# A change to a kernel

A Trainium2 kernel in raw Bass. Each change is traced through the code before it is run; then its result is given, and at the end why.

## The inputs

From the reference program:

~~~python
D_MODEL = 1024
BATCH = 1
SEQ = 256
DEPTH = 2
DEC_BATCH = 1
DEC_SEQ = 1024
PAST_LEN = 512
GRID_W = 64
DN_DK = 128
DN_DV = 128
DN_HEADS = (D_MODEL // 2) // DN_DV
DN_WIDTH = DN_HEADS * DN_DV
DN_CHUNK = 64
CONV_W = 3
SC_GROUPS = 4
SC_WIDTH = D_MODEL // 4
FO_GROUPS = 4
FO_GROUP_W = (D_MODEL // 4) // FO_GROUPS
FO_WIDTH = FO_GROUPS * FO_GROUP_W
D_MIX = DN_WIDTH + SC_WIDTH + FO_WIDTH
IN_SPLITS = (3 * DN_WIDTH, DN_WIDTH, DN_HEADS, DN_HEADS, DN_HEADS, DN_HEADS,
             SC_WIDTH, SC_WIDTH, SC_WIDTH, FO_WIDTH)
D_IN = sum(IN_SPLITS)
N_EXPERTS = 16
EC_CAPACITY = 2
D_EXPERT = 1024
N_MOD = 6
RMS_EPS = 1e-6
POS_BASE = 10000.0
kernel_name = 'hybrid_deltanet_conv_fourier_ec_diffusion_step'
_drawn_inputs = setup_inputs
def setup_inputs(seed: int = 0) -> dict:
    key = jax.random.key(seed)
    ks = jax.random.split(key, 24)
    f32 = jnp.float32
    nrm = lambda k, shape, s: jax.random.normal(k, shape, f32) * s
    dt = jnp.exp(jax.random.uniform(ks[11], (DEPTH, 2, DN_HEADS), f32,
                                    minval=math.log(1e-3), maxval=math.log(1e-1)))
    return {
        'x_prompt': nrm(ks[0], (BATCH, SEQ, D_MODEL), 1.0),
        'x_sample': nrm(ks[1], (DEC_BATCH, DEC_SEQ, D_MODEL), 1.0),
        'state_delta': nrm(ks[2], (DEC_BATCH, DEPTH, 2, DN_HEADS, DN_DK, DN_DV), DN_DK ** -0.5),
        'c': nrm(ks[3], (DEC_BATCH, D_MODEL), 1.0),
        'c_ctx': nrm(ks[4], (D_MODEL,), 1.0),
        'w_ada': nrm(ks[5], (DEPTH, D_MODEL, N_MOD * D_MODEL), 0.5 * D_MODEL ** -0.5),
        'b_ada': nrm(ks[6], (DEPTH, N_MOD * D_MODEL), 0.02),
        'norm1_w': 1.0 + nrm(ks[7], (DEPTH, D_MODEL), 0.02),
        'norm2_w': 1.0 + nrm(ks[8], (DEPTH, D_MODEL), 0.02),
        'w_in': nrm(ks[9], (DEPTH, D_MODEL, D_IN), D_MODEL ** -0.5),
        'dn_conv_w': nrm(ks[10], (DEPTH, CONV_W, 3 * DN_WIDTH), CONV_W ** -0.5),
        'dn_a_log': jnp.log(jax.random.uniform(ks[12], (DEPTH, 2, DN_HEADS), f32, minval=1.0, maxval=16.0)),
        'dn_dt_bias': jnp.log(jnp.expm1(dt)),
        'dn_norm_w': 1.0 + nrm(ks[13], (DEPTH, DN_DV), 0.02),
        'sc_conv_w': nrm(ks[14], (DEPTH, CONV_W, SC_WIDTH), CONV_W ** -0.5),
        'w_out': nrm(ks[15], (DEPTH, D_MIX, D_MODEL), D_MIX ** -0.5),
        'w_router': nrm(ks[16], (DEPTH, D_MODEL, N_EXPERTS), D_MODEL ** -0.5),
        'w_gate': nrm(ks[17], (DEPTH, N_EXPERTS, D_MODEL, D_EXPERT), D_MODEL ** -0.5),
        'w_up': nrm(ks[18], (DEPTH, N_EXPERTS, D_MODEL, D_EXPERT), D_MODEL ** -0.5),
        'w_down': nrm(ks[19], (DEPTH, N_EXPERTS, D_EXPERT, D_MODEL), D_EXPERT ** -0.5),
        'final_norm_w': 1.0 + nrm(ks[20], (D_MODEL,), 0.02),
    }
def setup_inputs(seed=0):
    import zlib
    import numpy as np
    out = dict(_drawn_inputs(seed))
    spreads = {}
    factors = {'state_delta': 5.7, 'norm2_w': 6.567, 'dn_norm_w': 8.0, 'final_norm_w': 2.945}
    for name, (base, spread) in spreads.items():
        noise = np.random.default_rng([zlib.crc32(name.encode()), seed]).standard_normal(out[name].shape)
        drawn = base * np.exp(spread * noise) if base else spread * noise
        out[name] = jnp.asarray(drawn.astype(out[name].dtype))
    for name, factor in factors.items():
        out[name] = (out[name] * factor).astype(out[name].dtype)
    return out
~~~

## The kernel

This version passes the check below. Parts that the changes do not touch are left out, as marked.

~~~python
from contextlib import ExitStack
import concourse.bass as bass
from concourse import mybir
F32 = mybir.dt.float32
BF16 = mybir.dt.bfloat16
U32 = mybir.dt.uint32
I32 = mybir.dt.int32
ALU = mybir.AluOpType
ACT = mybir.ActivationFunctionType
AX = mybir.AxisListType
ds = bass.ds
P = 128
D = 1024
KT = D // P
DEPTH = 2
LAT, CTX = 1024, 256
LT, CT = LAT // P, CTX // P
T = LT + CT
N = T * P
# ... lines 20 to 23 left out
EXPERTS = 16
CAPL, CAPC = 2 * LAT // EXPERTS, 2 * CTX // EXPERTS
CAP = CAPL + CAPC
LEVELS = [1, 2, 4, 8, 16, 32, 64]
EPS = 1e-6
BANK = 512
R_ADA, R_N1, R_N2, R_DNC, R_SCC, R_DNN = 0, 48, 56, 64, 100, 106
ROWS = 107
SH1, SC1, G1, SH2, SC2, G2 = 0, 8, 16, 24, 32, 40
Q_G, Q_NB, Q_B, Q_GC, Q_EG, Q_KEND, Q_END, Q_GL = range(8)
# ... lines 34 to 45 stand in the diff
        def sem(name):
            return ctx.enter_context(nc.semaphore(name))
        ring = sb("ring", [P, 6 * 4096])
        hT = ring[:, 0:KT * N].rearrange("p (k n) -> p k n", k=KT)
        yT = ring[:, KT * N:2 * KT * N]
        hw = ring[:, 2 * KT * N:].rearrange("p (j k c) -> p j k c", j=4, k=KT)
        area = sb("area", [P, 19200])
# ... lines 53 to 56 left out
        def pair(at):
            return area[:, at:at + 2560].rearrange("p (d c n) -> p d c n", d=2, n=P)
# ... lines 59 to 65 stand in the diff
            view = pair_of[:, 0, a:b, :]
            return bass.AP(view.tensor, view.offset, [view.ap[0], (2 * s, (b - a) * P // (2 * s)), (N + s, 2), (1, s)])
        def blocks(ap, s):
            return ap.rearrange("p c n -> p (c n)").rearrange("p (a h n) -> p a h n", h=2, n=s)
        spare = [area[:, at:at + N] for at in range(6400, 16640, N)]
        oo = area[:, 8960:10240].rearrange("p (c n) -> p c n", n=P)
        chain = sb("chain", [P, 4, 4, P])
        cst = sb("cst", [P, NCONST])
        ident, ones, triF, triB, strictF, strictB = (cst[:, P * i:P * i + P] for i in range(6))
# ... lines 75 to 78 left out
        eps_col = cst[:, P * 17:P * 17 + 1]
        qscale_col = cst[:, P * 17 + 1:P * 17 + 2]
        middle_col = cst[:, P * 17 + 2:P * 17 + 3]
        LM = sb("LM", [P, T, P])
# ... lines 83 to 88 left out
        A1 = sb("A1", [P, KT, 2])
        A2 = sb("A2", [P, KT, 2])
# ... lines 91 to 99 stand in the diff
        def ada_buffers(region):
            cut = region.rearrange("p (i k c) -> p i k c", i=5, k=KT)
            return [cut[:, 0], cut[:, 1]], cut[:, 2], cut[:, 3:5].rearrange("p i k c -> p (i k) c")
        ada_w = yT[:, 4 * N:4 * N + 4096].rearrange("p (k c) -> p k c", k=KT)
        ada_rows = yT[:, 4 * N + 4096:8 * N].rearrange("p (g c) -> p g c", g=2)
# ... lines 105 to 107 left out
                                               for i in range(4))
        hs = sb("hs", [P, 8, 2, T])
# ... lines 110 to 116 stand in the diff
        curi = sb("curi", [P, 2, 2], U32)
        xt = [area[:, 1024 * i:1024 * i + 1024] for i in range(2)]
# ... lines 119 to 146 left out
        QUARTERS, QW = P // CAPC, D // (P // CAPC)
# ... lines 148 to 154 left out
        PAB = [ps[:, 0:N], ps[:, 4 * BANK:4 * BANK + N]]
        GATE_TILES = [b // P for a, b in SPANS]
        GATE_ROWS = ps[:, 7 * BANK:8 * BANK]
        FILL = [ps[:, 3 * BANK:4 * BANK], ps[:, 7 * BANK:8 * BANK]]
# ... lines 159 to 163 left out
        def chunks(ap):
            return ap.rearrange("p (c n) -> p c n", n=P)
        def spread(col, n):
            return col.unsqueeze(len(col.shape)).to_broadcast(list(col.shape) + [n])
        def over(mat, n):
            return mat.unsqueeze(1).to_broadcast([P, n, P])
        local = []
        def lsem(name):
            s = sem(name)
            local.append(s)
            return s
        stored = lsem("stored")
        dve_step, pool_step = lsem("dve_step"), lsem("pool_step")
        shared = [lsem(f"phase_count{i}") for i in range(28)]
        (consts_in, pos_in, cond_ps, cond_ready, ada0_ps, row_pos_ps, pos_added, vectors_ps,
         vectors_ready, mod_rows_ready, mod_cols_ps) = shared[0:11]
        ada0_in, cond_zero = shared[11:15], shared[15]
        (gate_weights_in, xn_ready, x_squares, xnT_ps, hT_dve, hT_act, inv_ms, inv_rms, gate_rows_ps, gate_rows_sb) = (
# ... lines 182 to 189 stand in the diff
         h2_act, x2_squares, x2_inv_ms, x2_inv_rms, logits_exp, logits_max, mix_added, lists_ready,
         first_token_set, diag2_ready, g2_ps, logit_rows_ps, logit_rows_sb) = shared[0:20] + shared[22:24]
        x2_in = shared[20:22]
        (norm_w_in, y_squares, y_inv_ms, y_inv_rms, y_ready) = shared[0:5]
        hs_ready, hcw_ready, conv0 = (lsem(x) for x in (
            "hs_ready", "hcw_ready", "conv0"))
        ada_in = [lsem("ada_in0"), lsem("ada_in1")]
        ada_rows_sb, ada_rows_ps, ada_ps = lsem("ada_rows_sb"), lsem("ada_rows_ps"), lsem("ada_ps")
        ks_ps, vprime, vnew_ps, vnew_sb, upd_ps, o_half, o_done = (lsem(x) for x in (
            "ks_ps", "vprime", "vnew_ps", "vnew_sb", "upd_ps", "o_half", "o_done"))
# ... lines 200 to 212 stand in the diff
        ring_landed = [sem(f"ring_landed{i}") for i in range(6)]
        ring_free = [sem(f"ring_free{i}") for i in range(6)]
        epoch = []
        for b in range(2):
            e = {n: sem(f"{n}{b}") for n in (
# ... lines 218 to 223 left out
        ep_arrive = [sem(f"ep_arrive{b}") for b in range(2)]
        ep_go = [{x: sem(f"ep_go_{x}{b}") for x in ("pe", "act", "dve")} for b in range(2)]
        scattered = [sem("scattered_lat"), sem("scattered_ctx")]
# ... lines 227 to 245 left out
        def aff_tile(t):
            j, at = (t, 0) if t < 4 else (t - 4, 32) if t < LT else (t - LT, 64)
# ... lines 248 to 264 left out
        def meet(eng, who):
            eng.drain().then_inc(arrive, 1)
            eng.wait_ge(go[who], 1)
            eng.sem_clear(go[who])
# ... lines 269 to 295 left out
        ys_t = y_sample[0].rearrange("(t p) d -> t p d", p=P)
# ... lines 297 to 303 stand in the diff
            def load_ring(slot, e):
# ... lines 305 to 309 left out
            def take(s):
                sp.wait_ge(s, 1)
                sp.sem_clear(s)
# ... lines 313 to 348 left out
            for l in range(DEPTH):
# ... lines 350 to 359 left out
                if l == 0:
                    sp.wait_ge(cond_zero, 2)
                    first_weights()
                    for t in range(LT):
                        sp.wait_ge(pos_added, 2 * (t + 1))
                        sp.dma_start(xres_t[t], x0[t]).then_inc(x_kept, 16)
                    sp.dma_start(xres[LAT:N, :], x_prompt[0]).then_inc(x_kept, 16)
# ... lines 367 to 372 left out
                meet(sp, "sp")
                def head(h, following):
                    for s in range(2):
                        sp.dma_start(chain[:, s, 0], sd[ds(l * 8 + h + 4 * s, 1)].rearrange("a k v -> (a k) v")
# ... lines 377 to 382 stand in the diff
                    take(hw_free[0])
# ... lines 384 to 386 left out
                    sp.wait_ge(x_kept, 16 * (LT + 1))
                    sp.wait_ge(state_ready, 4 * CT)
# ... lines 389 to 465 left out
        def _(pe):
            mm = nc.tensor.matmul
            def transposes(dst, src, n=P):
                return nc.tensor.transpose(dst, src, ident[0:src.shape[0], 0:src.shape[0]])
# ... lines 470 to 498 left out
            def project(j, dst, part=range(KT)):
                for k in part:
                    for a, b in SPANS:
                        last = mm(dst[:, a:b], hw[:, j, k, :], hT[:, k, a:b], start=(k == 0), stop=(k == KT - 1))
                return last
            for l in range(DEPTH):
# ... lines 505 to 510 left out
                for t in range(T + 1):
                    if t < T:
                        pe.wait_ge(xn_ready, t + 1)
                        for k in range(KT):
                            if t >= 2 and t % 2 == 0 and k % 4 == 0:
                                pe.wait_ge((hT_act, hT_dve)[k // 4], 2 * t)
                            at = 2 * P * k + P * (t % 2)
# ... lines 518 to 534 left out
                    elif t > GATE_TILES[0]:
                        first_q(0, 2)
# ... lines 537 to 542 stand in the diff
                       start=True, stop=True)
                meet(pe, "pe")
                with nc.Fori(0, HEADS, engines=(mybir.EngineType.PE,), hint_back_edge=True) as h:
                    def ada_products(g):
                        pe.wait_ge(ada_in[g], 16)
                        for k in range(KT):
                            q = k % 4
# ... lines 550 to 575 stand in the diff
                        for _ in range(min(n, len(z_steps))):
                            k, half = z_steps.pop(0)
                            a, b = SPANS[half]
                            last = mm(FILL[half], hw[:, 3, k, :], hT[:, k, a:b], start=(k == 0), stop=(k == KT - 1))
# ... lines 580 to 598 stand in the diff
                                      start=True, stop=True)
                        last.then_inc(gram_ps, 1)
                    z_fill(4)
                    for g, (a, b) in enumerate(SETS):
                        pe.wait_ge(decayed, g + 1)
# ... lines 604 to 607 left out
                    pe.wait_ge(silu_done, 3)
                    for g, (a, b) in enumerate(SETS):
                        for cc in range(a, b):
                            last = transposes(chunks(BACK[g])[:, cc - a], chunks(v_silu)[:, cc])
                        last.then_inc(vtok_ps, 1)
# ... lines 613 to 675 left out
                    pe.wait_ge(fill_out, 3)
                    pe.wait_ge(qk_masked, 2)
# ... lines 678 to 684 stand in the diff
                                pe.wait_ge(state_ready, PREV[n] + 1)
                            elif x == 3:
# ... lines 687 to 695 left out
                        if step == 0:
                            pe.wait_ge(ada_rows_sb, 2)
                            pe.wait_ge(u_merged, 3 * len(LEVELS))
# ... lines 699 to 714 left out
                    for m in range(8):
                        last = transposes(chunks(FILL[m // 4])[:, m % 4], ada_rows[:, m // 4, P * (m % 4):P * (m % 4) + P])
                    last.then_inc(ada_ps, 1)
# ... lines 718 to 729 stand in the diff
                    for j in range(4):
                        n = 4 * t + j
# ... lines 732 to 778 left out
                for t in range(2):
# ... lines 780 to 788 left out
                    at = rest * BANK
# ... lines 790 to 799 left out
                def mix_part(i, half, ks):
                    at = (2 * (i % 2) + half) * BANK
# ... lines 802 to 869 left out
                def gather_T(b):
                    E = epoch[b]
# ... lines 872 to 885 left out
                with nc.Fori(0, EXPERTS // 2, engines=(mybir.EngineType.PE,), hint_back_edge=True) as i:
                    for b in range(2):
                        E = epoch[b]
                        pe.wait_ge(E["xe_sb"], 10)
                        for m in range(KT):
# ... lines 891 to 896 left out
                            for i in range(2):
                                at = (4 + m % 2) * BANK + CAP * i
# ... lines 899 to 911 left out
                        for half in range(2):
                            arrived(4 + half)
                            at = (6 + half) * BANK
# ... lines 915 to 918 left out
                        for k in range(KT):
                            for j in range(QUARTERS):
                                at = QW * (j % 2)
# ... lines 922 to 933 left out
        def _(act):
# ... lines 935 to 963 left out
            for l in range(DEPTH):
                for t in range(T + 1):
# ... lines 966 to 973 left out
                    if t >= 2 and t % 2 == 0:
                        u, s = t - 2, int(t - 2 >= LT)
                        act.wait_ge(xnT_ps, u + 2)
                        for k in range(4):
                            f(hT[:, k, P * u:P * u + 2 * P], ps[:, 2 * P * k:2 * P * k + 2 * P], ACT.Identity,
                              scale=A1[:, k, s:s + 1], bias=mod[:, SH1 + k, s:s + 1]).then_inc(hT_act, 1)
# ... lines 980 to 988 left out
                f(gs[:, Q_B], gate[:, 0:8], ACT.Exp, scale=-1.0).then_inc(gate_exp, 1)
                f(alog[:, 0, :], alog[:, 0, :], ACT.Exp).then_inc(gate_exp, 1)
                act.wait_ge(gate_abs, 1)
                f(gate_gc, gate_gc, ACT.Exp, scale=-1.0).then_inc(gate_log, 1)
                act.wait_ge(gate_abs, 2)
                f(gate_gl, gate_eg, ACT.Ln).then_inc(gate_log, 1)
                def squares(finished):
                    for n, cc in finished:
                        act.wait_ge(o_done, n + 1)
                        f(PP[:, cc], oo[:, cc], ACT.Square, accum_out=small[:, cc:cc + 1]).then_inc(o_sq, 1)
                with act.Fori(0, HEADS) as h:
                    def silu(j):
                        act.wait_ge(conv_done, j + 1)
                        dst = (kq[:, :, 1], kq[:, :, 0], chunks(v_silu))[j]
# ... lines 1003 to 1012 stand in the diff
                                act.wait_ge(gate_sums, 2)
# ... lines 1014 to 1024 stand in the diff
                                act.wait_ge(x_kept, 16 * (LT + 1))
                        f(spare[j], PAB[1 - j % 2], ACT.Copy, scale=hcw[:, 3 + j:4 + j]).then_inc(conv0, 1)
# ... lines 1027 to 1039 stand in the diff
                            last = f(vtok[:, cc], chunks(BACK[g])[:, cc - a], ACT.Copy, scale=key_norm[:, cc:cc + 1])
                        last.then_inc(vtok_ready, 1)
                    for i in range(6):
                        for g, (a, b) in enumerate(SETS):
                            act.wait_ge(prod_ps, 3 * i + g + 1)
                            f(PP[:, a:b], chunks(PROD[g])[:, 0:b - a], ACT.Copy).then_inc(prod_sb, 1)
                        for g, (a, b) in enumerate(SETS[0:3 if i < 5 else 0]):
                            act.wait_ge(back_ps, 3 * i + g + 1)
                            f(RS[:, a:b], chunks(BACK[g])[:, 0:b - a], ACT.Copy).then_inc(back_sb, 1)
                        if i == 0:
                            act.wait_ge(fill_ps, 1)
                            for half in range(2):
                                f(zT[:, 512 * half:512 * half + 512], FILL[half], ACT.Silu).then_inc(z_out, 1)
# ... lines 1053 to 1076 left out
                    f(small[:, 20:20 + T], small[:, 10:10 + T], ACT.Sqrt).then_inc(o_rms, 1)
                    meet(act, "act")
                for t in range(2):
# ... lines 1080 to 1085 stand in the diff
                    act.wait_ge(branch_ps, 4 * t + 3)
                    act.sem_inc(hw_free[1], 1)
                    f(spare[4 + t], PAB[0], ACT.Copy).then_inc(branch_act, 1)
                for n in range(4):
# ... lines 1090 to 1096 left out
                    else:
                        f(YF(t)[:, 0:HT], dst.rearrange("p (c n) -> p c n", n=256), ACT.Copy).then_inc(channel_dft_sb, 1)
# ... lines 1099 to 1109 left out
                for i in range(T):
# ... lines 1111 to 1127 left out
                    for k in range(KT if s else 4):
                        f(h2T[i % 2][:, k, :], ps[:, 4 * BANK + P * k:4 * BANK + P * k + P], ACT.Identity,
                          scale=A2[:, k, s:s + 1], bias=mod[:, SH2 + k, s:s + 1]).then_inc(h2_act, 1)
# ... lines 1131 to 1140 left out
                def modulate(b):
                    E = epoch[b]
                    act.wait_ge(E["xe_ps"], 1)
                    for k in range(4):
                        f(xeT[b][:, k, 0:CAPL], ps[:, P * k:P * k + P], ACT.Identity, scale=A2[:, k, 0:1],
                          bias=mod[:, SH2 + k, 0:1]).then_inc(E["xe_sb"], 1)
                modulate(0)
                with act.Fori(0, EXPERTS // 2):
                    for b in range(2):
                        E = epoch[b]
# ... lines 1151 to 1172 left out
        def _(dve):
# ... lines 1174 to 1209 left out
            for l in range(DEPTH):
# ... lines 1211 to 1259 left out
                with dve.Fori(0, HEADS) as h:
                    step.reset()
                    v.memset(chain[:, 2:4, 0], 0.0).then_inc(ctx_zero, 1)
                    v.tensor_copy(hs[:, 0:2].rearrange("p q d t -> p (q d) t"), gs[:, 0:2].rearrange(
                        "p q (d h) t -> p (q d) (h t)", d=2)[:, :, ds(h * T, T)]).then_inc(hs_ready, 1)
# ... lines 1265 to 1270 stand in the diff
                            ins = v.scalar_tensor_tensor(out=dst[:, lo + 1:hi], in0=src[:, lo:hi - 1],
                                                         scalar=hcw[:, j:j + 1], in1=dst[:, lo + 1:hi],
                                                         op0=ALU.mult, op1=ALU.add)
                        step(ins)
                        for lo, hi in SEGS:
                            ins = v.scalar_tensor_tensor(out=dst[:, lo:hi - 1], in0=src[:, lo + 1:hi],
                                                         scalar=hcw[:, 6 + j:7 + j], in1=dst[:, lo:hi - 1],
# ... lines 1278 to 1298 stand in the diff
                        v.tensor_tensor(MT[:, a:b], src[:, :, 0], LM[:, a:b], ALU.mult)
                        v.tensor_tensor(QK[:, 0, a:b], src[:, :, 1], DM[:, a:b], ALU.mult).then_inc(decayed, 1)
                    def merge_u(i, s, g, a, b):
# ... lines 1302 to 1304 left out
                        v.copy_predicated(both_ways(U, a, b, s), over(partner[i], b - a),
                                          blocks(chunks(PROD[g])[:, 0:b - a], s)).then_inc(u_merged, 1)
                    def merge_d(i, s, g, a, b):
# ... lines 1308 to 1310 left out
                        v.copy_predicated(both_ways(DD, a, b, s), over(partner[i], b - a),
                                          blocks(chunks(BACK[g])[:, 0:b - a], s)).then_inc(d_merged, 1)
# ... lines 1313 to 1340 left out
                    for stp, live in SCAN:
# ... lines 1342 to 1355 left out
                        for n, x, cc in live:
                            dve.wait_ge(upd_ps, n + 1)
                            v.scalar_tensor_tensor(out=chain[:, x, 0], in0=chain[:, x, 0],
                                                   scalar=hs[:, Q_GL, x % 2, cc:cc + 1], in1=XB(x)[:, P:2 * P],
                                                   op0=ALU.mult, op1=ALU.add).then_inc(state_ready, 1)
                            dve.wait_ge(o_half, n + 1)
# ... lines 1362 to 1368 stand in the diff
                    v.tensor_tensor(oo, oo, spread(small[:, 20:20 + T], P), ALU.mult).then_inc(o_normed, 1)
                    dve.wait_ge(ada_ps, 1)
                    for g in range(2):
                        step(v.tensor_reduce(ada_cols[:, 4 * g:4 * g + 4], FILL[g].rearrange(
# ... lines 1373 to 1516 left out
                def modulate(b):
                    E = epoch[b]
# ... lines 1519 to 1530 left out
                with dve.Fori(0, EXPERTS // 2) as i:
                    for b in range(2):
                        E = epoch[b]
                        for m in range(KT):
                            dve.wait_ge(E["gate_sb"], m + 1)
                            at = (4 + m % 2) * BANK + CAP
# ... lines 1537 to 1567 left out
        def _(pool):
            g = nc.gpsimd
            def ada_tile(buf, prod, sums, at, done, done0, chain_sem, n0):
# ... lines 1571 to 1576 left out
                for s in range(2):
# ... lines 1578 to 1580 left out
                    g.tensor_tensor(sums[:, at + s, :], prod[:, 0], prod[:, 1], ALU.add).then_inc(done, 1)
                    pool.wait_ge(done, done0 + s + 1)
                return n
            for l in range(DEPTH):
# ... lines 1585 to 1602 stand in the diff
                    g.tensor_tensor(QK[:, 1], QK[:, 0], over(triB, T), ALU.mult).then_inc(qk_masked, 1)
                    pool.wait_ge(qk_masked, 1)
                    g.tensor_tensor(QK[:, 0], QK[:, 0], over(triF, T), ALU.mult).then_inc(qk_masked, 1)
# ... lines 1606 to 1616 left out
                def gather(b, e):
                    E = epoch[b]
# ... lines 1619 to 1632 left out
                with pool.Fori(0, EXPERTS // 2) as i:
                    for b in range(2):
                        E, O = epoch[b], epoch[1 - b]
# ... lines 1636 to 1672 left out
def _constants():
# ... lines 1674 to 1676 left out
    parts = [row == col, np.ones((P, P)), row <= col, row >= col, row > col, row < col]
    beside = (row // 2 == col // 2) & (row != col)
    parts += [beside & (col % 2 == 0), beside & (col % 2 == 1), beside & ((col % 4 == 0) | (col % 4 == 3))]
    parts += [(row // (2 * s) == col // (2 * s)) & (row // s != col // s) for s in LEVELS[1:]]
    ang = 2 * np.pi * np.outer(i % 64, i % 64) / 64
# ... lines 1682 to 1687 stand in the diff
        ang = 2 * np.pi * (np.outer(np.arange(n), np.arange(n)) % n) / n
        return (np.stack([np.cos(ang), -np.sin(ang)]) / np.sqrt(n * 64)).astype(np.float32)
    quarter = D // 4
    omega = 10000.0 ** (-np.arange(quarter, dtype=np.float64) / quarter)
    def pos(n):
        a = np.arange(n)[:, None] * omega
        return np.concatenate([np.sin(a), np.cos(a)], axis=1).astype(np.float32)
# ... lines 1695 to 1715 left out
~~~

## The check

Each version is built for the chip and then run in the instruction-level simulator with its race detector on. The run must end, and the outputs must be finite and agree with the reference within bounds. A version can fail by a data race, a semaphore race, a deadlock, NaN or inf, wrong values, a read of memory that it has not written, or a refusal by the build. The simulator fills memory that was never written with NaN and refuses most reads of bytes that still belong to an earlier tile. The race detector takes semaphore waits and drains, with what follows from them, as order. Queue order serves between TensorE's matmuls and transposes, except in the row-tile case below; on another engine it does not order a compute instruction's write after an earlier compute instruction's read, whatever the distance. It also counts as data races, when nothing orders them, two engines on one PSUM bank and 32-partition quadrant, reads included; two matmuls from different row tiles of one tiling mode into one bank and quadrant; and two Pool instructions in which different Q7 cores both read or both write the same 16 partitions, the cores being counted from each operand's start partition. A wait on an engine's compute instruction covers its earlier compute instructions. Most reads of SBUF or PSUM bytes last written under another tensor's name are refused, padding included.

## Change 1, to the kernel above

~~~diff
--- before.py
+++ after.py
@@ -34,12 +34,13 @@
 SPANS = [(0, 512), (512, 1024), (1024, 1280)]
 GROUPS = [(0, 4), (4, 8), (8, 10)]
 SEGS = [(0, LAT), (LAT, N)]
-NCONST = 128 * (6 + 3 + len(LEVELS) - 1 + 2) + 3 + EXPERTS
+NCONST = 128 * (6 + 3 + len(LEVELS) - 1 + 2) + 3 + 48 + EXPERTS
 def trunk(nc, x_prompt, x_sample, state_delta, c, c_ctx, w_ada, b_ada, norm1_w, norm2_w, w_in, dn_conv_w,
           dn_a_log, dn_dt_bias, dn_norm_w, sc_conv_w, w_out, w_router, w_gate, w_up, w_down, final_norm_w,
           consts, dft_lat, dft_ctx, pos_row, pos_col, row_select, y_prompt, y_sample, new_state):
     xres = nc.dram_tensor("xres", (N, D), F32, kind="Internal").ap()
     xnorm = nc.dram_tensor("xnorm", (N, D), F32, kind="Internal").ap()
+    cumulated = nc.dram_tensor("cumulated", (2, T, P), F32, kind="Internal").ap()
     with ExitStack() as ctx:
         def sb(name, shape, dt=F32):
             return ctx.enter_context(nc.sbuf_tensor(name, shape, dt))
@@ -59,7 +60,7 @@
         U = area[:, 6400:8960].rearrange("p (d c n) -> p d c n", d=2, n=P)
         DD = area[:, 8960:11520].rearrange("p (d c n) -> p d c n", d=2, n=P)
         DM, MT, RS, PP = (area[:, at:at + N].rearrange("p (c n) -> p c n", n=P) for at in (11520, 12800, 14080, 15360))
-        LL, GT, QK = pair(11520), pair(16640), pair(16640)
+        GB, QK = pair(16640), pair(16640)
         D2, U2 = RS, PP
         v_silu = area[:, 2560:3840]
         def both_ways(pair_of, a, b, s):
@@ -91,9 +92,11 @@
         g1b = sb("g1b", [P, 2, D])
         crow = g1b[0:16, 0, 0:P]
         modrow = g1b[:].rearrange("p s d -> p (s d)")
+        cum_rows = g1b[0:32 + T, 1, 0:P]
         w48 = sb("w48", [P, KT, 48])
         w16, wr = w48[:, :, 0:32], w48[:, :, 16:48]
         quarter_sum = cst[:, NCONST - EXPERTS:NCONST]
+        query_rows, key_rows = (cst[:, at:at + 32] for at in (P * 17 + 3, P * 17 + 19))
         gate_rows = LM[:].rearrange("p c n -> p (c n)")
         logit_rows = area[:, 16256:16384]
         alog = sb("alog", [P, 2, 8])
@@ -110,7 +113,7 @@
         key_norm, key_scale = hs[:, Q_B, 0], hs[:, Q_B, 1]
         hcw = sb("hcw", [P, 16])
         small = sb("small", [P, 64])
-        key_log, query_floor = small[:, 40:40 + T], small[:, 50:50 + T]
+        key_square, query_floor = small[:, 40:52], small[:, 52:64]
         tw = sb("tw", [P, 2, 17])
         ix = sb("ix", [P, 2, 17], U32)
         cur = sb("cur", [P, 2, 2])
@@ -182,8 +185,8 @@
             shared[16:24] + shared[26:28])
         row_pos_sb, mod_ready = lsem("row_pos_sb"), lsem("mod_ready")
         (states_in, o_ms, o_rms, o_normed, oT_ps, conv_done, kv_ps, qk_squares, square_sums_ps, key_scaled,
-         vtok_ps, silu_done, key_log_ready, key_norms_ready, vtok_ready, state_ready, floor_ready, tri_gates,
-         betas_ready, exponent_ps, decay_ready, gram_ps, decayed, u_ready, d_ready, qk_masked) = shared[0:26]
+         vtok_ps, silu_done, key_square_ready, key_norm_ready, vtok_ready, state_ready, floor_ready, exponents_ready,
+         betas_ready, key_scale_ready, decay_ready, gram_ps, decayed, u_ready, d_ready, qk_masked) = shared[0:26]
         (tables_in, w_out_in, branch_ps, channel_dft_ps, position_dft_ps, g1_ps, branch_act,
          channel_dft_sb, middle_tap, g1_ready, sine_ready, branch_dve, diag_ready, halves_folded) = shared[0:14]
         (mix_ps, x2T_ps, logits_ps, aff_rows_ps, lists_ps, mix_gated, x2_normed, aff_ready, h2_dve,
@@ -200,13 +203,16 @@
         gate_exp, gate_abs, gate_log, gate_dve, gate_sum_ps, gate_sums, gate_exps, o_sq, fill_ps = (lsem(x) for x in (
             "gate_exp", "gate_abs", "gate_log", "gate_dve", "gate_sum_ps", "gate_sums", "gate_exps", "o_sq", "fill_ps"))
         fill_out, z_out, ctx_zero = lsem("fill_out"), lsem("z_out"), lsem("ctx_zero")
+        cum_rows_out, cum_rows_sb, cum_kept, cum_in = (lsem(x) for x in (
+            "cum_rows_out", "cum_rows_sb", "cum_kept", "cum_in"))
+        square_rows_ps, square_rows_sb = lsem("square_rows_ps"), lsem("square_rows_sb")
         mt_ps, lm_ready, u_ps, u_merged, d_merged, back_ps, back_sb, prod_ps, prod_sb = (lsem(x) for x in (
             "mt_ps", "lm_ready", "u_ps", "u_merged", "d_merged", "back_ps", "back_sb", "prod_ps", "prod_sb"))
         pairs_set, u2_ready, d2_ready = lsem("pairs_set"), lsem("u2_ready"), lsem("d2_ready")
         tile_in = [lsem(f"tile_in{t}") for t in range(T)]
         tile_out = [lsem(f"tile_out{i}") for i in range(4)]
         rows_in = lsem("rows_in")
-        arrive, x_kept = sem("arrive"), sem("x_kept")
+        arrive, x_kept, next_q_ps = sem("arrive"), sem("x_kept"), sem("next_q_ps")
         go = {x: sem(f"go_{x}") for x in ("pe", "act", "dve", "sp")}
         hw_landed, hw_free = [sem("hw_landed"), sem("hz_landed")], [sem("hw_free"), sem("hz_free")]
         ada_landed, ada_free = sem("ada_landed"), sem("ada_free")
@@ -297,7 +303,10 @@
         gate = ps[:, 7 * BANK:7 * BANK + 16 * T].rearrange("p (t j) -> p j t", j=16)
         gate_cum = FILL[1][:, 256:256 + 2 * T].rearrange("p (d t) -> p d t", d=2)
         gate_total = FILL[1][:, 256 + 2 * T:256 + 4 * T].rearrange("p (d t) -> p d t", d=2)
-        square_sums = FILL[1][:, 256 + 4 * T:256 + 6 * T].rearrange("p (j t) -> p j t", j=2)
+        cum_rows_ps = FILL[1][0:32 + T, 0:P]
+        SQUARE_SPANS = [(3 * P * j, min(3 * P * j + 3 * P, N)) for j in range(4)]
+        square_rows = area[:, 12800:12800 + 3 * P]
+        square_turned = FILL[0][:, 0:3 * P].rearrange("p (r j x) -> p x j r", j=4, x=32)
         block = ctx.enter_context(nc.Block())
         @block.sync
         def _(sp):
@@ -377,6 +386,12 @@
                                      ).then_inc(states_in, 16)
                     for g in range(2):
                         if g:
+                            sp.wait_ge(cum_rows_sb, 1)
+                            for d in range(2):
+                                sp.dma_start(cumulated[d], cum_rows[32 * d:32 * d + T]).then_inc(cum_kept, 16)
+                            sp.wait_ge(cum_kept, 32)
+                            sp.dma_start(GB.rearrange("p d c n -> p (d c n)"), cumulated.rearrange(
+                                "(a d) c n -> a (d c n)", a=1).to_broadcast([P, 2 * N])).then_inc(cum_in, 16)
                             sp.wait_ge(ada_rows_ps, 1)
                         sp.dma_start(ada_w, w_ada[ds(l, 1), :, ds(h * (8 * P) + (16 + 4 * g) * P, 4 * P)].rearrange(
                             "a (k p) c -> p (a k) c", p=P)).then_inc(ada_in[g], 16)
@@ -537,6 +552,7 @@
                     if t == T - 1:
                         first_q(1, KT)
                 first_q(2, KT)
+                pe.sem_inc(next_q_ps, 1)
                 pe.wait_ge(gate_rows_sb, 3)
                 for u in range(T):
                     mm(ps[:, 7 * BANK + 16 * u:7 * BANK + 16 * u + 16], gate_rows[:, P * u:P * u + P], quarter_sum,
@@ -550,26 +566,33 @@
                             last = mm(FILL[0][32 * q:32 * q + 32, :], cond32[:, k, :], ada_w[:, k, :],
                                       start=(k < 4), stop=(k >= 4))
                         last.then_inc(ada_rows_ps, 1)
-                    for j in (1, 2):
-                        if j == 2:
-                            ada_products(0)
-                            pe.wait_ge(conv_done, 1)
-                        last = project(j, PAB[1 - j % 2], range(4))
-                        if j == 2:
-                            pe.wait_ge(gate_exps, 3)
-                            pe.wait_ge(qk_squares, 2)
-                            for q in range(2):
-                                for cc in range(T):
-                                    last = mm(square_sums[:, q, cc:cc + 1], chunks(spare[4 + q])[:, cc], ones[:, 0:1],
-                                              start=True, stop=True)
-                            last.then_inc(square_sums_ps, 1)
-                        last = project(j, PAB[1 - j % 2], range(4, KT))
-                        last.then_inc(kv_ps, 1)
-                        if j == 1:
-                            pe.wait_ge(hs_ready, 1)
-                            mm(gate_cum[:, 0], triF, hs[:, Q_G, 0], start=True, stop=True)
-                            mm(gate_cum[:, 1], triB, hs[:, Q_G, 1], start=True, stop=True)
-                            mm(gate_total, ones, hs[:, Q_G], start=True, stop=True).then_inc(gate_sum_ps, 1)
+                    last = project(1, PAB[0], range(4))
+                    pe.wait_ge(hs_ready, 1)
+                    for d in range(2):
+                        last = mm(cum_rows_ps[32 * d:32 * d + T], hs[:, Q_G, d], (triF, triB)[d], start=True, stop=True)
+                    last.then_inc(cum_rows_out, 1)
+                    mm(gate_cum[:, 0], triF, hs[:, Q_G, 0], start=True, stop=True)
+                    mm(gate_cum[:, 1], triB, hs[:, Q_G, 1], start=True, stop=True)
+                    mm(gate_total, ones, hs[:, Q_G], start=True, stop=True).then_inc(gate_sum_ps, 1)
+                    last = project(1, PAB[0], range(4, KT))
+                    last.then_inc(kv_ps, 1)
+                    ada_products(0)
+                    pe.wait_ge(conv_done, 1)
+                    last = project(2, PAB[1], range(3))
+                    pe.wait_ge(ada_rows_sb, 1)
+                    pe.wait_ge(qk_squares, 2)
+                    for q, selector in ((4, query_rows), (5, key_rows)):
+                        for j, (a, b) in enumerate(SQUARE_SPANS):
+                            last = mm(FILL[0][32 * j:32 * j + 32, 0:b - a], selector, spare[q][:, a:b],
+                                      start=(q == 4), stop=(q == 5))
+                    last.then_inc(square_rows_ps, 1)
+                    last = project(2, PAB[1], range(3, 4))
+                    pe.wait_ge(square_rows_sb, 1)
+                    for r in range(3):
+                        last = transposes(FILL[0][:, P * r:P * r + P], square_rows[:, P * r:P * r + P])
+                    last.then_inc(square_sums_ps, 1)
+                    last = project(2, PAB[1], range(4, KT))
+                    last.then_inc(kv_ps, 1)
                     head_weights(1)
                     z_steps = [(k, half) for k in range(KT) for half in range(2)]
                     def z_fill(n):
@@ -580,19 +603,13 @@
                         if not z_steps:
                             last.then_inc(fill_ps, 1)
                     pe.wait_ge(conv_done, 2)
-                    pe.wait_ge(tri_gates, 2)
-                    for a, b in SPANS:
-                        for d in range(2):
-                            last = mm(PAB[0][:, a:b], (strictF, strictB)[d],
-                                      GT[:, d].rearrange("p c n -> p (c n)")[:, a:b], start=(d == 0), stop=(d == 1))
-                    last.then_inc(exponent_ps, 1)
-                    pe.wait_ge(ada_rows_sb, 1)
-                    pe.wait_ge(key_log_ready, 1)
-                    z_fill(3)
                     pe.wait_ge(silu_done, 2)
-                    pe.wait_ge(decay_ready, 1)
+                    pe.wait_ge(floor_ready, 1)
+                    pe.wait_ge(key_square_ready, 1)
+                    pe.wait_ge(gate_exps, 3)
                     for g, (a, b) in enumerate(SETS):
                         if g == 2:
+                            z_fill(3)
                             pe.wait_ge(conv_done, 3)
                         for cc in range(a, b):
                             last = mm(GRAM[g][:, 256 * (cc - a):256 * (cc - a) + 256], kq[:, cc, 0], kq[:, cc],
@@ -678,7 +695,7 @@
                     pe.wait_ge(ctx_zero, 1)
                     def next_q(k, span):
                         a, b = SPANS[span]
-                        mm(PAB[1][:, a:b], hw[:, 0, k, :], hT[:, k, a:b], start=(k == 0), stop=(k == KT - 1))
+                        return mm(PAB[1][:, a:b], hw[:, 0, k, :], hT[:, k, a:b], start=(k == 0), stop=(k == KT - 1))
                     for step, live in SCAN:
                         for n, x, cc in live:
                             if step:
@@ -718,12 +735,15 @@
                     for cc in range(T):
                         last = transposes(chunks(PAB[0])[:, cc], oo[:, cc])
                     last.then_inc(oT_ps, 1)
-                    for k in range(KT - 3, KT):
+                    next_q(KT - 3, 1).then_inc(arrive, 1)
+                    for k in range(KT - 2, KT):
                         next_q(k, 1)
                     for k in range(LT - CT, KT):
                         next_q(k, 0)
-                        next_q(k, 2)
-                    meet(pe, "pe")
+                        last = next_q(k, 2)
+                    last.then_inc(next_q_ps, 1)
+                    pe.wait_ge(go["pe"], 1)
+                    pe.sem_clear(go["pe"])
                 for t in range(2):
                     if t:
                         head_weights(0)
@@ -1003,10 +1023,14 @@
                         f(dst, chunks(spare[j]), ACT.Silu).then_inc(silu_done, 1)
                         if j < 2:
                             act.wait_ge(silu_done, j + 1)
+                            if j == 1:
+                                act.wait_ge(betas_ready, 1)
                             f(chunks(spare[4 + j]), kq[:, :, 1 - j], ACT.Square).then_inc(qk_squares, 1)
                     for j in range(3):
                         if j == 0:
                             act.wait_ge(hcw_ready, 1)
+                            act.wait_ge(next_q_ps, 1)
+                            act.sem_clear(next_q_ps)
                         else:
                             silu(j - 1)
                             if j == 2:
@@ -1014,11 +1038,12 @@
                                 f(hs[:, Q_EG], hs[:, Q_GC], ACT.Exp).then_inc(gate_exps, 1)
                                 f(hs[:, Q_END], hs[:, Q_END], ACT.Exp).then_inc(gate_exps, 1)
                                 f(hs[:, Q_GL], gate_total, ACT.Exp).then_inc(gate_exps, 1)
-                                act.wait_ge(floor_ready, 1)
-                                f(key_log, square_sums[:, 1], ACT.Ln, bias=eps_col).then_inc(key_log_ready, 1)
-                                act.wait_ge(key_log_ready, 1)
-                                f(key_norm, key_log, ACT.Exp, scale=0.5).then_inc(key_norms_ready, 1)
-                                f(key_scale, key_log, ACT.Exp, scale=-1.0).then_inc(key_norms_ready, 1)
+                                act.wait_ge(square_rows_ps, 1)
+                                f(square_rows, FILL[0][:, 0:3 * P], ACT.Copy).then_inc(square_rows_sb, 1)
+                                act.wait_ge(exponents_ready, 3)
+                                f(DM, GB[:, 0], ACT.Exp).then_inc(decay_ready, 1)
+                                act.wait_ge(key_square_ready, 1)
+                                f(key_norm, key_square[:, 0:T], ACT.Sqrt).then_inc(key_norm_ready, 1)
                             act.wait_ge(kv_ps, j)
                             if j == 2:
                                 act.sem_inc(hw_free[0], 1)
@@ -1027,13 +1052,11 @@
                         if j == 1:
                             act.wait_ge(ada_rows_ps, 1)
                             f(ada_rows[:, 0], FILL[0], ACT.Copy).then_inc(ada_rows_sb, 1)
-                    act.wait_ge(exponent_ps, 1)
-                    f(DM, chunks(PAB[0]), ACT.Exp).then_inc(decay_ready, 1)
                     silu(2)
                     for g, (a, b) in enumerate(SETS):
                         act.wait_ge(mt_ps, g + 1)
                         f(LM[:, a:b], chunks(PROD[g])[:, 0:b - a], ACT.Copy).then_inc(lm_ready, 1)
-                    act.wait_ge(key_norms_ready, 1)
+                    act.wait_ge(key_norm_ready, 1)
                     for g, (a, b) in enumerate(SETS):
                         act.wait_ge(vtok_ps, g + 1)
                         for cc in range(a, b):
@@ -1080,6 +1103,9 @@
                     if t:
                         act.wait_ge(branch_ps, 4 * t)
                         act.wait_ge(branch_dve, 2)
+                    else:
+                        act.wait_ge(next_q_ps, 1)
+                        act.sem_clear(next_q_ps)
                     f(spare[0], PAB[1], ACT.Copy).then_inc(branch_act, 1)
                     act.wait_ge(branch_dve, 2 * t + 1)
                     f(spare[2], spare[1], ACT.Copy, scale=cols[:, R_SCC + 2 + t:R_SCC + 3 + t]).then_inc(middle_tap, 1)
@@ -1265,6 +1291,13 @@
                     v.tensor_copy(hcw[:, 0:9], cols[:, ds(h + R_DNC, 33)][:, 0:33:4]).then_inc(hcw_ready, 1)
                     dve.wait_ge(hcw_ready, 1)
                     for j in range(3):
+                        if j == 1:
+                            dve.wait_ge(cum_rows_out, 1)
+                            v.tensor_copy(cum_rows, cum_rows_ps).then_inc(cum_rows_sb, 1)
+                            dve.wait_ge(gate_sum_ps, 1)
+                            v.tensor_copy(hs[:, Q_GC], gate_cum).then_inc(gate_sums, 1)
+                            dve.wait_ge(gate_sums, 1)
+                            v.tensor_tensor(hs[:, Q_END], gate_total, hs[:, Q_GC], ALU.subtract).then_inc(gate_sums, 1)
                         dve.wait_ge(conv0, j + 1)
                         src, dst = PAB[1 - j % 2], spare[j]
                         for lo, hi in SEGS:
@@ -1278,21 +1311,22 @@
                                                          op0=ALU.mult, op1=ALU.add)
                         ins.then_inc(conv_done, 1)
                         if j == 1:
-                            dve.wait_ge(gate_sum_ps, 1)
-                            v.tensor_copy(hs[:, Q_GC], gate_cum).then_inc(gate_sums, 1)
-                            dve.wait_ge(gate_sums, 1)
-                            v.tensor_tensor(hs[:, Q_END], gate_total, hs[:, Q_GC], ALU.subtract).then_inc(gate_sums, 1)
+                            dve.wait_ge(betas_ready, 1)
+                            dve.wait_ge(decay_ready, 1)
+                            step(v.tensor_tensor(LM[:], LM[:], DM, ALU.mult))
                             dve.wait_ge(square_sums_ps, 1)
-                            v.tensor_scalar(query_floor, square_sums[:, 0], EPS, EPS * P, ALU.add, ALU.mult
-                                            ).then_inc(floor_ready, 1)
-                            dve.wait_ge(key_norms_ready, 2)
+                            v.tensor_scalar(key_square.rearrange("p (j r) -> p j r", j=4), square_turned[:, 0], EPS, None,
+                                            ALU.add).then_inc(key_square_ready, 1)
+                            dve.wait_ge(key_square_ready, 1)
+                            v.reciprocal(key_scale, key_square[:, 0:T]).then_inc(key_scale_ready, 1)
+                            v.tensor_scalar(query_floor.rearrange("p (j r) -> p j r", j=4), square_turned[:, 16], EPS, EPS * P,
+                                            ALU.add, ALU.mult).then_inc(floor_ready, 1)
+                            dve.wait_ge(key_scale_ready, 1)
+                            step(v.tensor_tensor(LM[:], LM[:], spread(key_scale, P), ALU.mult))
                             v.tensor_tensor(hs[:, Q_NB], hs[:, Q_NB], key_scale.unsqueeze(1).to_broadcast([P, 2, T]), ALU.mult
                                             ).then_inc(key_scaled, 1)
                             dve.wait_ge(key_scaled, 1)
                             v.tensor_tensor(hs[:, Q_KEND], hs[:, Q_END], hs[:, Q_NB], ALU.mult).then_inc(key_scaled, 1)
-                    dve.wait_ge(betas_ready, 1)
-                    dve.wait_ge(decay_ready, 1)
-                    step(v.tensor_tensor(LM[:], LM[:], DM, ALU.mult))
                     for g, (a, b) in enumerate(SETS):
                         dve.wait_ge(gram_ps, g + 1)
                         src = GRAM[g][:, 0:256 * (b - a)].rearrange("p (c j n) -> p c j n", j=2, n=P)
@@ -1362,7 +1396,7 @@
                             v.tensor_tensor(oo[:, cc], XB(x)[:, 0:P], oo[:, cc], ALU.add).then_inc(o_done, 1)
                     dve.wait_ge(o_done, NSCAN)
                     dve.wait_ge(o_sq, T)
-                    step(v.scalar_tensor_tensor(out=small[:, 10:10 + T], in0=small[:, 0:T], scalar=1.0 / P, in1=query_floor,
+                    step(v.scalar_tensor_tensor(out=small[:, 10:10 + T], in0=small[:, 0:T], scalar=1.0 / P, in1=query_floor[:, 0:T],
                                                 op0=ALU.mult, op1=ALU.add))
                     v.reciprocal(small[:, 10:10 + T], small[:, 10:10 + T]).then_inc(o_ms, 1)
                     dve.wait_ge(o_rms, 1)
@@ -1585,18 +1619,20 @@
                 meet_pool(pool)
                 with pool.Fori(0, HEADS):
                     pool.wait_ge(hs_ready, 1)
-                    for d in range(2):
-                        g.tensor_tensor(GT[:, d], over((triF, triB)[d], T), spread(hs[:, Q_G, d], P), ALU.mult
-                                        ).then_inc(tri_gates, 1)
                     for pairs in (D2, U2):
                         g.tensor_copy(pairs, over(ident, T)).then_inc(pairs_set, 1)
-                    pool.wait_ge(silu_done, 2)
-                    g.tensor_copy(U.rearrange("p d c n -> p (d c) n"), over(ident, 2 * T)).then_inc(u_ready, 1)
-                    pool.wait_ge(key_scaled, 1)
                     g.tensor_tensor(LM[:], over(strictB, T), spread(hs[:, Q_NB, 0], P), ALU.mult).then_inc(pool_step, 1)
                     g.tensor_tensor(MT, over(strictF, T), spread(hs[:, Q_NB, 1], P), ALU.mult).then_inc(pool_step, 1)
                     pool.wait_ge(pool_step, 2)
                     g.tensor_tensor(LM[:], LM[:], MT, ALU.add).then_inc(betas_ready, 1)
+                    pool.wait_ge(cum_in, 16)
+                    pool.wait_ge(gate_sums, 1)
+                    for d in range(2):
+                        g.tensor_tensor(GB[:, d], GB[:, d], spread(hs[:, Q_GC, d], P), ALU.subtract).then_inc(exponents_ready, 1)
+                    pool.wait_ge(exponents_ready, 2)
+                    g.tensor_tensor(GB[:, 0], GB[:, 0], GB[:, 1], ALU.min).then_inc(exponents_ready, 1)
+                    pool.wait_ge(silu_done, 2)
+                    g.tensor_copy(U.rearrange("p d c n -> p (d c) n"), over(ident, 2 * T)).then_inc(u_ready, 1)
                     pool.wait_ge(silu_done, 3)
                     g.tensor_copy(DD.rearrange("p d c n -> p (d c) n"), over(ident, 2 * T)).then_inc(d_ready, 1)
                     pool.wait_ge(u_merged, 3 * 3)
@@ -1682,6 +1718,7 @@
     same = row // 64 == col // 64
     parts += [np.cos(ang) * same, np.sin(ang) * same]
     parts += [np.full((P, 1), EPS), np.full((P, 1), -0.5 * np.log(P)), (-1.0) ** row / np.sqrt(LAT * 64)]
+    parts += [np.zeros((P, 16)), np.ones((P, 16)), np.zeros((P, 16))]
     parts += [row % 32 == np.arange(EXPERTS)[None, :]]
     consts = np.concatenate([p.astype(np.float32) for p in parts], axis=1)
     def dft(n):
~~~

### Trace

**1. The hunks.**
- Constants: NCONST grows by 48 columns. A DRAM tensor `cumulated` of (2, 10, 128) is added.
- Views: `GB` takes 16640..19200 of `area`, where `GT` was, and `LL` goes. `cum_rows` is g1b[0:42, 1, 0:128]. `query_rows` and `key_rows` are views of `cst`. `key_square` and `query_floor` are 12 columns each of `small`.
- Semaphores: `cum_rows_out`, `cum_rows_sb`, `cum_kept`, `cum_in`, `square_rows_ps`, `square_rows_sb` and `next_q_ps` are new. Several shared names change within `shared[0:26]`.
- PSUM views: `cum_rows_ps` is FILL[1][0:42, 0:128] (bank 7). `square_turned` is in FILL[0] (bank 3). `square_rows` is area 12800..13184.
- SP: two stores to `cumulated`, then a broadcast load into `GB`.
- PE: row cumulations, square rows and their transposes. The exponent product is gone, and the meeting at the head's end is split.
- ACT: waits on `next_q_ps`, a copy of the square rows, an exp of `GB` and a Sqrt.
- DVE: `cum_rows` copy before the j=1 convolution, then norms and LM products inside j==1.
- Pool: LM is made early, then subtractions and a min in `GB`.
- `_constants`: 16 zeros, 16 ones, 16 zeros.

**2. Constants.** `query_rows` starts at 2179 and reads 16 zeros, then 16 ones. `key_rows` starts at 2195 and reads 16 ones, then 16 zeros. The three old columns end at 2178, and `quarter_sum` stays last: 2176 + 3 + 48 + 16. Rows 0..15 of each quadrant therefore get key sums and rows 16..31 get query sums, which matches `square_turned[:, 0]` and `[:, 16]`.

**3. Square rows.** SQUARE_SPANS gives (0,384), (384,768), (768,1152), (1152,1280). Each j has its own quadrant, so `start=(q == 4)` clears only that quadrant's bits, and q=5 adds. Does the narrow j=3 span leave unwritten bytes? Partitions 96..127, columns 128..383, were written by `ada_products(0)` over all 512 columns, so they are finite, and they reach only chunks 10 and 11. `reciprocal` takes `[:, 0:T]`, and so does the o_ms read. In bank 3, ACT copies after `square_rows_ps` while PE goes on only in PAB[1] (banks 4 to 6); the transposes wait for `square_rows_sb`. The earlier ada rows are protected by `ada_rows_sb`.

**4. Area overlaps.** `spare[4]` is 11520 (DM) and `spare[5]` is 12800 (MT). ACT's square into `spare[5]` waits `betas_ready`, after Pool's last MT read. `square_rows` overwrites `spare[5]` after `square_rows_ps`, so PE has read it. DM is written later on ACT, and the same wait covers PE's read of `spare[4]`. U (6400..8960) is set after `silu_done` 2.

**5. Exponent values.** cum_rows_ps[t, n] = sum over p of g[p, t]·triF[p, n], the transpose of `gate_cum`. With log decays at most 0, for n>p the forward difference is at most 0 and the backward one at least 0, so `min` keeps the forward one; n<p is the mirror. The removed product gave cum[n] − cum[p] over the same halves. The values agree.

**6. The DMA chain.** SP waits `cum_rows_sb`, stores two blocks of 10 rows, waits `cum_kept` 32 and then loads `GB`. Pool waits `cum_in` 16 before touching `GB`. Copying partitions 10..31 of `cum_rows_ps` reads columns that the layer's gate products wrote (columns 0..159 of bank 7, 128 partitions), so they are not unwritten.

**7. The split meeting.** PE now increments `arrive` on `next_q(KT - 3, 1)`, and five more groups of products follow it. Can the next head read PAB[1] early? ACT's first copy waits `next_q_ps` 1, attached to the last product. For head 0 the value comes from `pe.sem_inc`, which alone is no completion signal; the following `meet(pe, "pe")` drains PE before ACT enters the loop. ACT clears it each time before PE's next increment, which comes after `kv_ps` work and `o_done`. After the last head the `else` branch at t=0 takes it.

**8. Bank 7 in the first half of a head.** PE issues:
`last = mm(cum_rows_ps[32 * d:32 * d + T], ...)` for d = 0, 1
`last.then_inc(cum_rows_out, 1)`
`mm(gate_cum[:, 0], triF, ...)`
`mm(gate_cum[:, 1], triB, ...)`
`mm(gate_total, ones, ...).then_inc(gate_sum_ps, 1)`.
The last three write columns 256..295 of FILL[1] on all 128 partitions. FILL[1] is `ps[:, 7 * BANK:8 * BANK]`, the bank of `cum_rows_ps`.

DVE at j == 1 issues:
`dve.wait_ge(cum_rows_out, 1)`
`v.tensor_copy(cum_rows, cum_rows_ps)`
`dve.wait_ge(gate_sum_ps, 1)`.
The read covers quadrants 0 and 1 of bank 7. The question is whether anything orders it after or before the three later products.

**9. Looking for an order.** The wait on `cum_rows_out` covers PE's work up to the d=1 product and nothing later. The `gate_sum_ps` wait stands behind the copy. Before the copy DVE also waited for `conv0` 1, which comes from ACT's copy of PAB[1]; ACT there waits on `hcw_ready` and `next_q_ps`. That orders it after the previous head's PE work only. In the other direction, PE has no wait between the `cum_rows_out` increment and `gate_cum`; `cum_rows_sb` is waited only by SP. So the pair is unordered both ways. The Trainium skill's PSUM page makes the unit bank × quadrant, not address, so disjoint columns do not help. The simulated times may lie apart, since DVE first does the j=0 convolution, but that distance is not a wait.

**10. Remaining places.** The later z products into FILL[1] come after `gate_exps` 3, hence after `gate_sums` and the copy. DVE's read of `square_turned` follows `square_sums_ps`, and PE returns to FILL[0] in `z_fill` only after `floor_ready` and `key_square_ready`. DM is read by DVE after `decay_ready`. The waits form no cycle: `conv_done` 2 does not need `square_sums_ps`, because its increment stands before the norms.

**11. Weighing.** The values, the DMA chain, the overlaps and the split meeting hold on the printed lines. The bank 7 pair of step 8 lacks an order on every schedule: the DVE read of `cum_rows_ps` against PE's `gate_cum` and `gate_total` writes in quadrants 0 and 1. It arises in the first head of layer 0. The forecast is a data race reported as a PSUM bank conflict.

Verdict before the run: it fails with a data race (chance of passing: 10 in 100).

### Result

The version was refused by the build.

~~~text
AssertionError: tensor_tensor on nc.gpsimd: min with in0 dt.float32, in1 dt.float32 and out dt.float32 has no Pool-engine datapath: with a floating-point out the Pool engine runs only pow, or add, subtract and mult on floating-point inputs (neuron-cc: NCC_IBIR766 "the Pool engine only supports pow/add/subtract/mult for float TensorTensor", or NCC_IXCG966 / NCC_IXCG083 when in0 is a 32- or 64-bit integer); use nc.vector.tensor_tensor
  line 1750, in kernel: trunk(nc, *args)
  line 1601, in trunk: @block.gpsimd
  line 1633, in _: g.tensor_tensor(GB[:, 0], GB[:, 0], GB[:, 1], ALU.min).then_inc(exponents_ready, 1)
~~~

## Trying a fix

The build refuses `g.tensor_tensor(GB[:, 0], GB[:, 0], GB[:, 1], ALU.min)`: with a floating-point output the Pool engine's `tensor_tensor` runs only pow, add, subtract and mult. `GB` is float32 and the change added this line. The other printed Pool `tensor_tensor` calls use `subtract`, `mult` or `add`. The minimum can run on another engine, after both Pool subtractions and before ACT's `exponents_ready` 3. DVE at j == 1 suits: it already waits there for `decay_ready`, and `conv_done` 2 is already sent. The refusal also hid the pair of steps 8 and 9: DVE reads `cum_rows_ps` in bank 7 while PE may write `gate_cum` and `gate_total` there. Taking the `gate_sum_ps` wait before that copy orders them, without a new PE wait.

~~~diff
--- before.py
+++ after.py
@@ -1294,6 +1294,6 @@
                         if j == 1:
                             dve.wait_ge(cum_rows_out, 1)
+                            dve.wait_ge(gate_sum_ps, 1)
                             v.tensor_copy(cum_rows, cum_rows_ps).then_inc(cum_rows_sb, 1)
-                            dve.wait_ge(gate_sum_ps, 1)
                             v.tensor_copy(hs[:, Q_GC], gate_cum).then_inc(gate_sums, 1)
                             dve.wait_ge(gate_sums, 1)
@@ -1312,4 +1312,6 @@
                         ins.then_inc(conv_done, 1)
                         if j == 1:
+                            dve.wait_ge(exponents_ready, 2)
+                            v.tensor_tensor(GB[:, 0], GB[:, 0], GB[:, 1], ALU.min).then_inc(exponents_ready, 1)
                             dve.wait_ge(betas_ready, 1)
                             dve.wait_ge(decay_ready, 1)
@@ -1630,6 +1632,4 @@
                     for d in range(2):
                         g.tensor_tensor(GB[:, d], GB[:, d], spread(hs[:, Q_GC, d], P), ALU.subtract).then_inc(exponents_ready, 1)
-                    pool.wait_ge(exponents_ready, 2)
-                    g.tensor_tensor(GB[:, 0], GB[:, 0], GB[:, 1], ALU.min).then_inc(exponents_ready, 1)
                     pool.wait_ge(silu_done, 2)
                     g.tensor_copy(U.rearrange("p d c n -> p (d c) n"), over(ident, 2 * T)).then_inc(u_ready, 1)
~~~

DVE takes the float32 minimum after `exponents_ready` 2 and raises the count to the 3 that ACT awaits, so the total is unchanged. The two subtractions need `cum_in` and `gate_sums`, both fed before the j == 1 convolution, so no cycle closes. PE returns to bank 7 only after `gate_exps` 3, hence after the copy. The risk left is in omitted lines: clearing of semaphores, reuse of `g1b` and `small`, and the split meeting. Chance of passing: 72 in 100.

The patched version passed the check.

The run confirms that the build accepts the minimum on DVE and that the checked run ends with right values; the patched version was not run on a chip. The patch cures the fault for the check. The fp32 minimum itself had to leave Pool, but its value need not: Pool could select with triangle masks, by mult and add, which was not tried. The wait moved for bank 7 was not tested alone. Another way to order that pair, also untried: a PE wait on `cum_rows_sb` before `gate_cum`.

## Why change 1 failed

The list of operations that Pool accepts in a floating-point `tensor_tensor` comes from the build's message. It is applied while the kernel is traced, before any instruction is simulated, so the refusal tested nothing about ordering. Before the change the exponents came from PE products over Pool's `ALU.mult` results, inside the rule, and no minimum was needed.

On a chip. The build refuses this version, so no program exists and nothing reaches a chip.

The trace in hindsight. No step tested the engine against the operation. Step 1 listed "then subtractions and a min in `GB`", step 5 checked only that `min` gives the right values, and step 6 stopped at Pool's wait on `cum_in`. That Pool could run this operation was assumed.

Steps 8 and 9 named a separate fault in bank 7, and by the PSUM page's bank and quadrant rule it stands in the printed lines. No run showed it: the build refused first, and the patched version already orders the two sides. The forecast of step 11, a data race reported as a PSUM bank conflict, was therefore not the failure that came.

Step 7 miscounts. After `next_q(KT - 3, 1)` come two products for span 1 and four in the last loop, six and not five. Its conclusion stands.

To carry over. When a change adds an elementwise instruction to Pool, check its operation against its dtypes before any ordering: for a floating-point output the builder accepts in `tensor_tensor` only pow, add, subtract and mult, so a correct and well-ordered fp32 `tensor_tensor` minimum is still refused.
